# A change to a kernel

A Trainium2 kernel in raw Bass. Each change is traced through the code before it is run; then its result is given, and at the end why.

## The inputs

From the reference program:

~~~python
D_MODEL = 4096
BATCH = 1
SEQ = 256
DEPTH = 2
HEAD_DIM = 128
D_MIX = D_MODEL
BRANCH_WIDTH = D_MIX // 4
GLA_HEADS = BRANCH_WIDTH // HEAD_DIM
GLA_DK = HEAD_DIM // 2
GLA_DV = HEAD_DIM
GLA_RANK = 16
GLA_TAU = 16.0
GLA_CHUNK = 64
SWA_HEADS = BRANCH_WIDTH // HEAD_DIM
SWA_KV_HEADS = SWA_HEADS // 4
SWA_GROUP = SWA_HEADS // SWA_KV_HEADS
SWA_WINDOW = 128
DIFF_HEADS = BRANCH_WIDTH // HEAD_DIM
DIFF_DQK = HEAD_DIM // 2
DIFF_DV = HEAD_DIM
Q_BLOCK = 128
LRU_WIDTH = BRANCH_WIDTH
LRU_BLOCKS = BRANCH_WIDTH // HEAD_DIM
LRU_BLOCK_DIM = LRU_WIDTH // LRU_BLOCKS
LRU_C = 8.0
CONV_WIDTH = 4
NORM_EPS = 1e-6
IN_SPLITS = (
    GLA_HEADS * GLA_DK, GLA_HEADS * GLA_DK, GLA_HEADS * GLA_DV, GLA_RANK,
    SWA_HEADS * HEAD_DIM, SWA_KV_HEADS * HEAD_DIM, SWA_KV_HEADS * HEAD_DIM,
    DIFF_HEADS * 2 * DIFF_DQK, DIFF_HEADS * 2 * DIFF_DQK, DIFF_HEADS * DIFF_DV,
    LRU_WIDTH, D_MIX,
)
D_IN = sum(IN_SPLITS)
kernel_name = 'hybrid_parallel_heads_block'
~~~

The reference program's inputs, by name, type and shape:

~~~text
x: float32 [1, 256, 4096]
norm_w: float32 [2, 4096]
w_in: float32 [2, 4096, 11792]
w_out: float32 [2, 4096, 4096]
gla_w_up: float32 [2, 16, 512]
gla_b_up: float32 [2, 512]
gla_norm_w: float32 [2, 128]
swa_q_norm: float32 [2, 128]
swa_k_norm: float32 [2, 128]
swa_sinks: float32 [2, 8]
diff_q_norm: float32 [2, 64]
diff_k_norm: float32 [2, 64]
diff_lq1: float32 [2, 64]
diff_lk1: float32 [2, 64]
diff_lq2: float32 [2, 64]
diff_lk2: float32 [2, 64]
diff_out_norm: float32 [2, 128]
lru_conv_w: float32 [2, 4, 1024]
lru_conv_b: float32 [2, 1024]
lru_w_r: float32 [2, 8, 128, 128]
lru_b_r: float32 [2, 1024]
lru_w_i: float32 [2, 8, 128, 128]
lru_b_i: float32 [2, 1024]
lru_lambda: float32 [2, 1024]
~~~

## The kernel

This version passes the check below. Parts that the changes do not touch are left out, as marked.

~~~python
import math
from contextlib import ExitStack
import concourse.bass as bass
from concourse import mybir
F32 = mybir.dt.float32
F32R = mybir.dt.float32r
ALU = mybir.AluOpType
ACT = mybir.ActivationFunctionType
AX = mybir.AxisListType
P = 128
def hybrid_trunk(nc, x, norm_w, w_in, w_out, gla_w_up, gla_b_up, gla_norm_w,
                 swa_q_norm, swa_k_norm, swa_sinks, diff_q_norm, diff_k_norm,
                 diff_lq1, diff_lk1, diff_lq2, diff_lk2, diff_out_norm,
                 lru_conv_w, lru_conv_b, lru_w_r, lru_b_r, lru_w_i, lru_b_i, lru_lambda, out):
    DEPTH, D, D_IN = w_in.shape
    SEQ = x.shape[1]
    T = SEQ // P
    KT = D // P
    NC = 512
# ... lines 20 to 24 left out
    BW = D // 4
    DK = 64
# ... lines 27 to 30 left out
    MASKED = 1e30
# ... lines 32 to 38 left out
    J_GQ, J_GK, J_GV, J_SQ, J_RX, J_KV, J_DQ, J_DK, J_DV, J_GATE, J_OUT, CHUNKS = \
        0, 1, 2, (4, 8), (5, 7), 6, 9, 11, 13, 15, 23, 31
    IN_COLS = ([i * NC for i in range(4)] + [C_SWA, C_RX, C_SWA + 2 * NC, C_RX + NC, C_SWA + NC]
               + [C_DIFF + i * NC for i in range(6)] + [C_GATE + i * NC for i in range(8)])
    J_RANK = J_GV
    J_GLA, J_KEYS, J_SWA, J_DIFF = J_GV + 2, J_KV + 1, J_KV + 2, J_GATE + 1
# ... lines 45 to 49 left out
    Q_NORM, Q_LRU, Q_SQ, Q_SK, Q_DQ, Q_DK, Q_LAM, Q_YS, Q_SINK, Q_SLOPE, NQ = \
        0, 32, 104, 105, 106, 107, 108, 112, 144, 152, 160
    ctx = ExitStack()
    with ctx:
        def sb(name, shape, dt=F32):
            return ctx.enter_context(nc.sbuf_tensor(name, shape, dt))
        def sem(name):
            return ctx.enter_context(nc.semaphore(name))
        A = sb("act", [P, KT, 2, SEQ], F32R)
        F = sb("act_T", [P, KT * SEQ])
        YB = sb("mix_Y", [P, T * D])
# ... lines 61 to 71 left out
        par = sb("par", [P, DEPTH, NQ])
# ... lines 73 to 78 left out
        Y = YB[:, 0:6 * BW].rearrange("p (t n) -> p t n", t=T)
        x_in_sb = YB[:, :].rearrange("p (t n) -> p t n", t=T)
        rx = YB[:, 6 * BW:].rearrange("p (h n) -> p h n", h=HEADS)
        gq = F[:, 0:1024].rearrange("p (t n) -> p t n", t=T)
        gk = F[:, 1024:2048].rearrange("p (t n) -> p t n", t=T)
        kT_swa = F[:, 2048:2560]
        skv = F[:, 3072:4096].rearrange("p (t n) -> p t n", t=T)
        dk = F[:, 4096:6144].rearrange("p (t n) -> p t n", t=T)
        dv = F[:, 6144:8192].rearrange("p (t n) -> p t n", t=T)
        def cut(base, size):
            return MIX[:, base:base + size]
# ... lines 90 to 99 stand in the diff
        inv_rms = cut(2560, T * (AR + 1)).rearrange("p (t n) -> p t n", t=T)
        g_aT = MIX[0:AR + 1, 2688:2944]
        g_wup = MIX[0:AR + 1, 3072:3584]
        wa_raw = cut(3584, KT * RANK).rearrange("p (k n) -> p k n", k=KT)
        s_qn, s_qT = cut(0, 256), cut(256, 256)
        s_s, s_p, s_pT = cut(512, 384), cut(896, 384), cut(1280, 384)
        s_sm = small[:, 0:16]
        s_sq = cut(1664, 256)
        k_n = cut(0, 512)
        l_xc = cut(2180, 256)
        l_ri = cut(2436, 512)
        l_t, l_a = F[:, 0:256], F[:, 256:512]
        l_l2, l_l1, l_u = F[:, 512:768], F[:, 768:1024], F[:, 1024:1280]
# ... lines 113 to 119 stand in the diff
        d_w, d_wT = cut(3328, 384), cut(3712, 384)
        d_osq = cut(4096, 256)
        d_sm = small[:, 32:64]
        x_old = cut(0, 1024).rearrange("p (t n) -> p t n", t=T)
        x_new = cut(1024, 1024).rearrange("p (t n) -> p t n", t=T)
        x_sq = cut(2048, 512)
        main = [ctx.enter_context(nc.psum_tensor(f"main{t}", [P, NC], F32)) for t in range(T)]
        M = [ctx.enter_context(nc.psum_tensor(f"mixer{k}", [P, NC], F32)) for k in range(6)]
        norm_in, rows_in = sem("norm_in"), sem("rows_in")
        consts, consts_dve = sem("consts"), sem("consts_dve")
        norm_turned, norm_ready = sem("norm_turned"), sem("norm_ready")
        par_turned, par_chain, par_exp_in, par_exp = sem("par_turned"), sem("par_chain"), sem("par_exp_in"), sem("par_exp")
        w_landed = [sem(f"w_landed{s}") for s in range(RAW)]
        w_hi_ready, w_lo_ready, w_used = sem("w_hi_ready"), sem("w_lo_ready"), sem("w_used")
        a_hi, a_lo = sem("act_hi_ready"), sem("act_lo_ready")
# ... lines 135 to 141 stand in the diff
        G = {n: sem("gla_" + n) for n in
             "logit e l1 min g sums exps dec qkd kst turned U qkT S AT ATcopied ATmasked o sq ssq ln rstd y".split()}
        S = {n: sem("swa_" + n) for n in
             "sq ssq ln rstd qn turned qT scores s max neg p sink den rden pT pTc o y".split()}
        K = {n: sem("swak_" + n) for n in "ssq ln rstd kn turned kT".split()}
        L = {n: sem("lru_" + n) for n in
             "w_landed c0 c1 c2 xc gates r i t a ln1 d ix sf u h".split()}
        DF = {n: sem("diff_" + n) for n in
              "ssq sqk ln rstd qkn turned qkT scores s max neg p rp coef w0 w wT wTc o osq oln orstd y".split()}
        x_in = [sem(f"x_in{i}") for i in range(9)]
        x_T, x_F = sem("x_turned"), sem("x_copied")
        x_sq_dve, x_sq_act = sem("x_squared_dve"), sem("x_squared_act")
        x_loaded, x_added, x_stored = sem("x_loaded"), sem("x_added"), sem("x_stored")
        end_stored = sem("end_stored")
        rs_sum, rs_ln, rs_ready = sem("rs_sum"), sem("rs_ln"), sem("rs_ready")
        block = ctx.enter_context(nc.Block())
        X_PIECES = ((0, NC // 2), (NC // 2, NC // 2)) + tuple((i * NC, NC) for i in range(1, 8))
# ... lines 159 to 168 left out
        def _(sp):
            def weights(layer, j, g):
                n = group(layer, j, g)
                rows = slice(g * KG * P, (g + 1) * KG * P)
                if j < J_OUT:
                    src = w_in[layer, rows, IN_COLS[j]:IN_COLS[j] + NC]
                else:
                    src = w_out[layer, rows, (j - J_OUT) * NC:(j - J_OUT + 1) * NC]
# ... lines 177 to 180 left out
            def x_piece(i):
                base, size = X_PIECES[i]
# ... lines 183 to 208 left out
        def _(pool):
            pool.memset(ident[:, :], 0.0).then_inc(consts, 1)
            pool.wait_ge(consts, 1)
            pool.affine_select(out=ident[:, :], in_=ident[:, :], compare_op=ALU.not_equal, fill=1.0,
                               base=0, pattern=[[-1, P]], channel_multiplier=1).then_inc(consts, 1)
            pool.memset(par[:, :, Q_LAM + 1:Q_YS], 0.0)
            for h in range(HEADS):
                pool.memset(par[:, :, Q_SLOPE + h:Q_SLOPE + h + 1], -2.0 ** -(h + 1.0)).then_inc(consts, 1)
# ... lines 217 to 219 left out
            pool.iota(dist[:, 0:P], pattern=[[-1, P]], base=0, channel_multiplier=1,
                      allow_small_or_imprecise_dtypes=True).then_inc(consts, 1)
            pool.iota(dist[:, P:3 * P], pattern=[[-1, 2 * P]], base=P, channel_multiplier=1,
                      allow_small_or_imprecise_dtypes=True).then_inc(consts, 1)
            pool.wait_ge(consts, 7 + HEADS)
            pool.affine_select(out=tri[:, :], in_=tri[:, :], compare_op=ALU.is_ge, fill=0.0,
                               base=0, pattern=[[1, P]], channel_multiplier=-1).then_inc(consts, 1)
            pool.affine_select(out=suf[:, :], in_=suf[:, :], compare_op=ALU.is_gt, fill=0.0,
                               base=0, pattern=[[-1, P]], channel_multiplier=1).then_inc(consts, 1)
            pool.affine_select(out=dist[:, 0:P], in_=dist[:, 0:P], compare_op=ALU.is_ge, fill=MASKED,
                               base=0, pattern=[[-1, P]], channel_multiplier=1).then_inc(consts, 1)
            pool.affine_select(out=dist[:, P:3 * P], in_=dist[:, P:3 * P], compare_op=ALU.is_ge,
                               fill=MASKED, base=P, pattern=[[-1, 2 * P]],
                               channel_multiplier=1).then_inc(consts, 1)
            pool.wait_ge(consts, 11 + HEADS)
            pool.memset(tri[0:DK, DK:P], 0.0).then_inc(consts, 1)
            pool.memset(suf[DK:P, 0:DK], 0.0).then_inc(consts, 1)
            for c in range(2):
                pool.memset(chunk1[c * DK:(c + 1) * DK, c:c + 1], 1.0 / TAU).then_inc(consts, 1)
            def load_rank(layer):
                for q in range(2):
                    pool.dma_start(g_wup[q * RANK:(q + 1) * RANK, :], gla_w_up[layer, :, :]).then_inc(a_up, 16)
                pool.dma_start(g_wup[AR:AR + 1, :], gla_b_up[layer:layer + 1, :]).then_inc(a_up, 16)
                pool.dma_start(wa_raw, w_in[layer, :, C_A:C_A + RANK].rearrange(
# ... lines 244 to 255 stand in the diff
                    pool.wait_ge(DF["y"], layer * 8 + 8)
                elif f:
                    pool.wait_ge(x_added, f * T)
                src = x if layer == 0 else out
                if layer:
                    pool.wait_ge(x_stored, ((layer - 1) * 8 + i + 1) * 16)
                pool.dma_start(x_old, src[0, :, i * NC:(i + 1) * NC].rearrange("(t p) n -> p t n", p=P)
# ... lines 263 to 268 left out
            def rows(dst, src):
                pool.dma_start(dst, src).then_inc(rows_in, 16)
            r1, r2 = MIX[:, 0:128], MIX[0:76, 128:256]
            rows(r1[64:128, :], lru_conv_w.rearrange("l w (n p) -> (l w n) p", p=P))
            for q, src in enumerate((lru_conv_b, lru_b_r, lru_b_i, lru_lambda)):
                rows(r2[16 * q:16 * q + 16, :], src.rearrange("l (n p) -> (l n) p", p=P))
            for q, src in enumerate((gla_norm_w, swa_q_norm, swa_k_norm, diff_out_norm)):
                rows(r2[64 + 2 * q:66 + 2 * q, :], src)
            for q, src in enumerate((diff_q_norm, diff_k_norm)):
                for c in range(2):
                    rows(r2[72 + 2 * q:74 + 2 * q, c * DK:(c + 1) * DK], src)
            for l in range(DEPTH):
                rows(par[:, l, Q_SINK:Q_SINK + HEADS], swa_sinks[l, :].partition_broadcast(P))
                for q, src in enumerate((diff_lq1, diff_lk1, diff_lq2, diff_lk2)):
                    rows(cut(512 + (4 * l + q) * DK, DK), src[l, :].partition_broadcast(P))
# ... lines 284 to 294 left out
        def _(act):
            def split_hi(layer, stage_of, g):
# ... lines 297 to 302 left out
                base = Q_YS if stage_of else Q_NORM
                for k in range(KG * g, KG * g + KG):
                    ins = act.activation(A[:, k, 0, :], F[:, k * SEQ:(k + 1) * SEQ], ACT.Copy,
                                         scale=par[:, layer, base + k:base + k + 1])
                ins.then_inc(a_hi, 1)
            def split_input_hi(q):
                act.wait_ge(x_T, q + 1)
                for k in range(KG):
                    kt = KG * q + k
                    ins = act.activation(A[:, kt, 0, :], M[2 + q % 4][:, k * SEQ:(k + 1) * SEQ], ACT.Copy,
                                         scale=par[:, 0, Q_NORM + kt:Q_NORM + kt + 1])
                ins.then_inc(a_hi, 1)
            def hi(layer, j, g):
# ... lines 316 to 319 left out
                act.activation(w_hi[:, n % HI, :, :], w_raw[:, n % RAW, :, :],
                               ACT.Copy).then_inc(w_hi_ready, 1)
            def evacuate(layer, j, t, dst, func):
# ... lines 323 to 327 left out
                act.activation(dst[:, t, :], main[t][:, :], func, scale=rstd[:, t:t + 1]).then_inc(main_free, 1)
            def rsqrt(dst, src, n, ln, done, u):
                act.activation(dst, src, ACT.Ln, scale=1.0 / n, bias=eps[:, :]).then_inc(ln, 1)
                act.wait_ge(ln, u)
                act.activation(dst, dst, ACT.Exp, scale=-0.5).then_inc(done, 1)
            def gla(u, g):
                if g == 4:
                    act.wait_ge(G["logit"], u + 1)
                    for t in range(T):
                        ins = act.activation(g_e[:, t * P:(t + 1) * P], M[0][:, t * P:(t + 1) * P], ACT.Abs,
                                             scale=rstd[:, t:t + 1])
                    ins.then_inc(G["e"], 1)
                    act.wait_ge(G["e"], u * 2 + 1)
                    act.activation(g_e, g_e, ACT.Exp, scale=-1.0).then_inc(G["e"], 1)
                    act.wait_ge(G["e"], u * 2 + 2)
                    act.activation(g_l1, g_e, ACT.Ln, bias=one[:, :]).then_inc(G["l1"], 1)
                if g == 6:
                    act.wait_ge(G["sums"], u + 1)
                    if u and u % 4 == 0:
                        act.wait_ge(x_stored, u // 4 * 8 * 16)
                    act.activation(g_eb, M[1][:, 0:256], ACT.Exp)
# ... lines 349 to 362 stand in the diff
                if g == 7:
                    act.wait_ge(K["ssq"], layer + 1)
                    rsqrt(s_sm[:, 4:8], s_sm[:, 0:4], P, K["ln"], K["rstd"], layer + 1)
                if g == 13:
                    act.wait_ge(K["turned"], layer + 1)
                    act.activation(kT_swa, M[2][:, :], ACT.Copy, scale=par[:, layer, Q_SK:Q_SK + 1]).then_inc(K["kT"], 1)
            def swa(layer, i, g):
                u = layer * 8 + i
                if g == 1:
                    act.wait_ge(S["ssq"], u + 1)
                    rsqrt(s_sm[:, 2:4], s_sm[:, 0:2], P, S["ln"], S["rstd"], u + 1)
                if g == 7:
                    act.wait_ge(S["turned"], u + 1)
                    act.activation(s_qT, M[0][:, 0:256], ACT.Copy, scale=par[:, layer, Q_SQ:Q_SQ + 1]).then_inc(S["qT"], 1)
                if g == 10:
# ... lines 378 to 382 left out
                    act.activation(s_sm[:, 10:12], s_sm[:, 6:8], ACT.Exp,
                                   bias=par[:, layer, Q_SINK + i:Q_SINK + i + 1]).then_inc(S["sink"], 1)
            def lru(layer, i, g):
                u = layer * 8 + i
                def p(q):
                    return par[:, layer, Q_LRU + 8 * q + i:Q_LRU + 8 * q + i + 1]
# ... lines 389 to 397 left out
                if g == 11:
                    act.wait_ge(L["r"], u + 1)
                    act.activation(l_t, l_ri[:, 0:256], ACT.Tanh, scale=p(7), bias=tiny[:, :]).then_inc(L["t"], 1)
                    act.preload_act_table_set("natural_log_exp_and_others")
                    act.activation(l_a, l_ri[:, 0:256], ACT.Exp, scale=p(8)).then_inc(L["a"], 1)
                if g == 12:
                    act.wait_ge(L["t"], u + 1)
                    act.activation(l_l2, l_t, ACT.Ln, scale=2.0)
                    act.activation(l_l1, l_t, ACT.Ln, bias=one[:, :]).then_inc(L["ln1"], 1)
                if g == 13:
                    act.wait_ge(L["d"], u + 1)
                    act.activation(l_l2, l_l2, ACT.Exp, scale=0.5).then_inc(L["sf"], 1)
            def diff(layer, head, s):
                u = layer * 8 + head
                col = 2 * BW + head * P
                if s == "norm":
                    act.wait_ge(DF["ssq"], u + 1)
# ... lines 415 to 423 stand in the diff
                    for c in range(2):
                        b = c * 384
# ... lines 426 to 430 left out
                if s == "out":
                    act.wait_ge(DF["o"], u + 1)
                    for t in range(T):
                        ins = act.activation(d_osq[:, t * P:(t + 1) * P], M[4][:, t * P:(t + 1) * P], ACT.Square,
# ... lines 435 to 439 left out
                    for t in range(T):
                        ins = act.activation(Y[:, t, col:col + P], M[4][:, t * P:(t + 1) * P], ACT.Copy,
                                             scale=small[:, 28 + t:29 + t])
                    ins.then_inc(DF["y"], 1)
            def gate_out(layer, i, g, hooks=(8, 10)):
                if g in hooks and i < 6:
                    half = hooks.index(g)
                    act.wait_ge(gate_T, layer * 16 + i * 2 + half + 1)
                    base = i * 1024 + half * 512
                    act.activation(F[:, base:base + 512], M[5][:, :], ACT.Copy).then_inc(gate_F, 1)
            def copy_rx(layer, i, half, bank):
                act.wait_ge(rx_T, layer * 4 + i * 2 + half + 1)
                h = 4 * i + 2 * half
                act.activation(rx[:, h:h + 2, :], M[bank][:, :].rearrange("p (h n) -> p h n", h=2),
                               ACT.Copy).then_inc(rx_F, 1)
# ... lines 455 to 461 left out
            def copy_x(layer, i, half):
                f = layer * 8 + i
                act.wait_ge(x_T, NG + f * 2 + half + 1)
                base = i * 1024 + half * 512
                act.activation(F[:, base:base + 512], M[half][:, :], ACT.Copy).then_inc(x_F, 1)
# ... lines 467 to 493 left out
            def project(layer, j, t):
# ... lines 495 to 501 left out
                elif done < J_GV + 2:
                    base = (done - J_GV) * NC
                    evacuate(layer, done, t, Y[:, :, base:base + NC], ACT.Copy)
                elif done in J_SQ:
                    base = J_SQ.index(done) * NC + BW
# ... lines 507 to 519 left out
                elif done < J_DK:
                    base = (done - J_DQ) * NC + 2 * BW
                    evacuate(layer, done, t, Y[:, :, base:base + NC], ACT.Copy)
                elif done < J_DV:
                    base = (done - J_DK) * NC
                    evacuate(layer, done, t, dk[:, :, base:base + NC], ACT.Copy)
                elif done < J_GATE:
                    base = (done - J_DV) * NC
# ... lines 528 to 543 left out
            for layer in range(DEPTH):
                for j in range(CHUNKS):
                    for g in range(NG):
# ... lines 547 to 556 left out
                        if j == 1 and layer == 0 and g in (7, 9):
# ... lines 558 to 560 left out
                            else:
                                act.activation(cut(1600, 16), cut(1600, 16), ACT.Exp, scale=-1.0).then_inc(par_exp, 1)
                        if j == J_RANK - 1 and g == 12:
                            act.wait_ge(wa_landed, layer * 16 + 16)
                            act.activation(wa[:, :, 0:RANK], wa_raw, ACT.Copy).then_inc(wa_hi_ready, 1)
                        if j == J_RANK + 1 and g == 3:
                            act.wait_ge(a_sum, layer + 1)
                            act.activation(g_aT, M[1][0:AR + 1, 0:256], ACT.Copy).then_inc(a_copied, 1)
                        if J_GLA <= j < J_GLA + 4:
# ... lines 570 to 576 stand in the diff
                            copy_rx(layer, 1, (6, 13).index(g), 4)
                        if J_SWA <= j < J_SWA + 8:
                            swa(layer, j - J_SWA, g)
# ... lines 580 to 602 left out
        def _(dve):
            def split_lo(layer, stage_of, g):
                dve.wait_ge(a_hi, split_at(layer, stage_of, g))
                base = Q_YS if stage_of else Q_NORM
# ... lines 607 to 611 left out
            def split_input_lo(q):
                dve.wait_ge(a_hi, q + 1)
                for k in range(KG):
                    kt = KG * q + k
                    ins = dve.scalar_tensor_tensor(
                        out=A[:, kt, 1, :], in0=M[2 + q % 4][:, k * SEQ:(k + 1) * SEQ],
                        scalar=par[:, 0, Q_NORM + kt:Q_NORM + kt + 1],
# ... lines 619 to 627 left out
            def v3(a):
                return a.rearrange("p (t n) -> p t n", t=T)
            def gla(layer, i, g):
                u = layer * 4 + i
                vcol = i * 2 * P
# ... lines 633 to 641 left out
                if g == 6:
                    dve.wait_ge(G["exps"], u + 1)
                    dve.wait_ge(main_free, evacuated(layer, J_GV + 1))
                    q = gq[:, :, i * P:(i + 1) * P]
                    k = gk[:, :, i * P:(i + 1) * P]
# ... lines 647 to 676 stand in the diff
                                      ALU.add).then_inc(G["ssq"], 1)
# ... lines 678 to 685 stand in the diff
                if g == 5:
                    dve.wait_ge(main_free, evacuated(layer, J_KV))
                    dve.wait_ge(G["g"], layer * 4 + 4)
                    for t in range(T):
                        for h in range(2):
                            b = 2 * h + t
                            k = skv[:, t, h * P:(h + 1) * P]
                            ins = dve.tensor_tensor_reduce(k_n[:, b * P:(b + 1) * P], k, k, 1.0, 0.0, ALU.mult, ALU.add,
# ... lines 694 to 703 left out
            def swa(layer, i, g):
                u = layer * 8 + i
                col = i * P + BW
                if g == 0:
                    q = Y[:, :, col:col + P]
                    sq = v3(s_sq)
                    dve.tensor_tensor(sq, q, q, ALU.mult).then_inc(S["sq"], 1)
                    dve.wait_ge(S["sq"], u + 1)
                    dve.tensor_reduce(s_sm[:, 0:2], sq, AX.X, ALU.add).then_inc(S["ssq"], 1)
# ... lines 713 to 718 left out
                if g == 9:
                    dve.wait_ge(S["scores"], u + 1)
                    dve.scalar_tensor_tensor(out=s_s, in0=dist_swa[:, :], scalar=par[:, layer, Q_SLOPE + i:Q_SLOPE + i + 1],
                                             in1=M[1][:, 0:384], op0=ALU.mult, op1=ALU.add).then_inc(S["s"], 1)
# ... lines 723 to 728 left out
                if g == 11:
                    dve.wait_ge(S["sink"], u + 1)
                    dve.tensor_tensor(s_sm[:, 12:14], s_sm[:, 8:10], s_sm[:, 10:12], ALU.add).then_inc(S["den"], 1)
# ... lines 732 to 743 left out
            def lru(layer, i, g):
# ... lines 745 to 747 left out
                if g == 3:
                    dve.wait_ge(rx_F, layer * 4 + i // 2 + 1)
                    dve.tensor_scalar(l_xc, rx[:, i, :], p(3), p(4), ALU.mult, ALU.add).then_inc(L["c0"], 1)
                    for q, (prev, done) in ((2, ("c0", "c1")), (1, ("c1", "c2")), (0, ("c2", "xc"))):
                        dve.wait_ge(L[prev], u + 1)
                        dve.scalar_tensor_tensor(out=l_xc[:, 3 - q:SEQ], in0=rx[:, i, 0:SEQ - 3 + q], scalar=p(q),
                                                 in1=l_xc[:, 3 - q:SEQ], op0=ALU.mult, op1=ALU.add).then_inc(L[done], 1)
# ... lines 755 to 759 left out
                if g == 13:
# ... lines 761 to 765 left out
                    dve.tensor_tensor_scan(rx[:, i, :], l_a, l_u, 0.0, ALU.mult, ALU.add).then_inc(L["h"], 1)
            def gate_mult_h(layer, i, g, hooks=(7, 9)):
                if g in hooks and i >= 6:
                    half = hooks.index(g)
                    dve.wait_ge(gate_T, layer * 16 + i * 2 + half + 1)
                    base = i * 1024 + half * 512
# ... lines 772 to 775 left out
            def diff(layer, head, s):
# ... lines 777 to 779 left out
                if s == "sq":
                    dve.wait_ge(main_free, evacuated(layer, J_DK + 1))
                    dve.tensor_tensor(v3(d_sq[:, 0:256]), q, q, ALU.mult)
                    dve.tensor_tensor(v3(d_sq[:, 256:512]), k, k, ALU.mult).then_inc(DF["sqk"], 1)
                    dve.wait_ge(DF["sqk"], u + 1)
                    dve.tensor_reduce(d_sm[:, 0:8], d_sq.rearrange("p (k n) -> p k n", k=8), AX.X,
                                      ALU.add).then_inc(DF["ssq"], 1)
# ... lines 787 to 808 left out
                if s == "w":
# ... lines 810 to 823 left out
                    dve.scalar_tensor_tensor(out=d_w[:, P:384], in0=d_p[:, 512:768], scalar=d_sm[:, 27:28],
                                             in1=d_w[:, P:384], op0=ALU.mult, op1=ALU.add).then_inc(DF["w"], 1)
# ... lines 826 to 832 left out
            def add_x(layer, i):
# ... lines 834 to 840 left out
                for t in range(T):
# ... lines 842 to 845 left out
                    dve.tensor_tensor(x_new[:, t, :], x_old[:, t, :], main[t][:, :], ALU.add).then_inc(main_free, 1)
                    dve.wait_ge(main_free, n * T + t + 1)
                    dve.sem_inc(x_added, 1)
            def x_rms(layer):
# ... lines 850 to 852 left out
                dve.tensor_reduce(small[:, 30:32], ssq[:, :, :], AX.X, ALU.add).then_inc(rs_sum, 1)
# ... lines 854 to 897 left out
            def parameters(g):
# ... lines 899 to 960 left out
                if g == 15:
                    dve.wait_ge(consts, 15 + HEADS)
                    link(dve.tensor_scalar(dist_swa[:, :], dist[:, :], float(P), MASKED, ALU.is_ge, ALU.mult))
# ... lines 964 to 968 left out
            dve.tensor_copy(par[:, :, Q_NORM:Q_NORM + KT], M[0][:, 0:64].rearrange("p (l k) -> p l k", l=2)
# ... lines 970 to 973 left out
            for layer in range(DEPTH):
                for j in range(CHUNKS):
                    for g in range(NG):
# ... lines 977 to 987 left out
                            rank_lo(layer)
                        if j == J_RANK + 1 and g == 4:
# ... lines 990 to 999 stand in the diff
                            swa_keys(layer, g)
                        if J_SWA <= j < J_SWA + 8:
                            swa(layer, j - J_SWA, g)
                            lru(layer, j - J_SWA, g)
                        if j == J_DIFF - 1:
# ... lines 1005 to 1012 stand in the diff
                        if J_GATE < j <= J_OUT:
                            gate_mult_h(layer, j - J_GATE - 1, g)
                        if J_DIFF <= j < J_DIFF + 4:
# ... lines 1016 to 1018 left out
                            if g in (3, 5):
                                diff(layer, i * 2 + 1, "sq" if g == 3 else "norm")
                            if g in (13, 15) and i < 3:
                                diff(layer, i * 2 + 2, "sq" if g == 13 else "norm")
# ... lines 1023 to 1032 left out
        def _(pe):
            def mm(out_, lhsT, rhs, start, stop):
                return pe.matmul(out_, lhsT, rhs, start=start, stop=stop, skip_group_check=True)
# ... lines 1036 to 1087 left out
            def turn_rx(layer, i, half, bank):
                pe.wait_ge(rx_out, layer * 2 + i + 1)
                if i == 0:
                    pe.wait_ge(G["S"], (layer * 4 + J_RX[0] + 1 - J_GLA) * 3 + 3)
# ... lines 1092 to 1099 left out
            def gla(layer, i, g):
                u = layer * 4 + i
                vcol = i * 2 * P
                if g == 1:
# ... lines 1104 to 1106 left out
                    for t in range(T):
                        ins = mm(M[0][:, t * P:(t + 1) * P], g_aT[:, t * P:(t + 1) * P],
                                 g_wup[:, i * P:(i + 1) * P], t == 0, True)
                    ins.then_inc(G["logit"], 1)
                if g == 3:
# ... lines 1112 to 1116 left out
                    for t in range(T):
                        mm(M[1][:, t * P:(t + 1) * P], tri[:, :], g_g[:, t * P:(t + 1) * P], t == 0, True)
                        mm(M[1][:, 256 + t * P:256 + (t + 1) * P], suf[:, :], g_g[:, t * P:(t + 1) * P], False, True)
                        ins = mm(M[2][:, 2 * t:2 * t + 2], g_g[:, t * P:(t + 1) * P], chunk1[:, :], t == 0, True)
                    ins.then_inc(G["sums"], 1)
                if g == 6:
                    pe.wait_ge(G["qkd"], u + 1)
                    for t in range(T):
                        pe.transpose(M[3][:, t * P:(t + 1) * P], g_qd[:, t * P:(t + 1) * P], ident[:, :])
# ... lines 1126 to 1159 stand in the diff
                u = layer * 8 + i
                kv = (i // 4) * 256
# ... lines 1162 to 1166 left out
                if g == 5:
                    pe.wait_ge(K["kT"], layer + 1)
                    pe.wait_ge(S["qT"], u + 1)
                    mm(M[1][:, 0:P], s_qT[:, 0:P], kT_swa[:, kv:kv + P], True, True)
                    mm(M[1][:, P:3 * P], s_qT[:, P:2 * P], kT_swa[:, kv:kv + 2 * P], False, True).then_inc(S["scores"], 1)
# ... lines 1172 to 1176 left out
                if g == 11:
# ... lines 1178 to 1181 left out
                    mm(M[3][:, 0:P], s_pT[:, 0:P], skv[:, 0, vc:vc + P], True, True)
                    mm(M[3][:, P:2 * P], s_pT[:, P:2 * P], skv[:, 0, vc:vc + P], False, False)
                    mm(M[3][:, P:2 * P], s_pT[:, 2 * P:3 * P], skv[:, 1, vc:vc + P], False, True).then_inc(S["o"], 1)
            def lru(layer, i, g):
                u = layer * 8 + i
                if g == 6:
# ... lines 1188 to 1191 left out
                    mm(M[5][:, 0:256], l_w[:, 0, :], l_xc, True, True)
                    mm(M[5][:, 256:512], l_w[:, 1, :], l_xc, False, True).then_inc(L["gates"], 1)
            def diff(layer, head, s):
# ... lines 1195 to 1200 left out
                        ins = pe.transpose(M[0][:, 256 + t * P:256 + (t + 1) * P], d_kn[:, t * P:(t + 1) * P],
                                           ident[:, :])
                    ins.then_inc(DF["turned"], 1)
# ... lines 1204 to 1211 stand in the diff
                    for b in range(3):
                        ins = pe.transpose(M[3][:, b * P:(b + 1) * P], d_w[:, b * P:(b + 1) * P], ident[:, :])
                    ins.then_inc(DF["wT"], 1)
                if s == "o":
# ... lines 1216 to 1219 left out
                    mm(M[4][:, 0:P], d_wT[:, 0:P], dv[:, 0, hcol:hcol + P], True, True)
                    mm(M[4][:, P:2 * P], d_wT[:, P:2 * P], dv[:, 0, hcol:hcol + P], False, False)
                    mm(M[4][:, P:2 * P], d_wT[:, 2 * P:3 * P], dv[:, 1, hcol:hcol + P], False, True).then_inc(DF["o"], 1)
# ... lines 1223 to 1243 left out
            for layer in range(DEPTH):
                for j in range(CHUNKS):
                    for g in range(NG):
# ... lines 1247 to 1257 left out
                        if j == 1 and layer == 0 and g == 0:
                            pe.wait_ge(rows_in, N_ROWS * 16)
                            pe.transpose(M[2][:, 0:P], MIX[:, 0:P], ident[:, :])
# ... lines 1261 to 1267 stand in the diff
                            turn_rx(layer, 1, (4, 10).index(g), 4)
                        if j == J_KEYS and g == 10:
                            pe.wait_ge(K["kn"], layer + 1)
                            pe.wait_ge(G["dec"], layer * 4 + 4)
                            for b in range(4):
                                ins = pe.transpose(M[2][:, b * P:(b + 1) * P], k_n[:, b * P:(b + 1) * P], ident[:, :])
                            ins.then_inc(K["turned"], 1)
# ... lines 1275 to 1303 left out
~~~

## The check

Each version is built for the chip and then run in the instruction-level simulator with its race detector on. The run must end, and the outputs must be finite and agree with the reference within bounds. A version can fail by a data race, a semaphore race, a deadlock, NaN or inf, wrong values, a read of memory that it has not written, or a refusal by the build. The simulator fills memory that was never written with NaN and refuses most reads of bytes that still belong to an earlier tile.

## Change 1, to the kernel above

~~~diff
--- before.py
+++ after.py
@@ -90,10 +90,10 @@
         g_e, g_l1, g_g = cut(0, 256), cut(256, 256), cut(512, 256)
         g_eb, g_enb, g_es = cut(768, 256), cut(1024, 256), cut(1280, 256)
         g_qd, g_kd = cut(1536, 256), cut(1792, 256)
-        g_ks = F[:, 4096:4608].rearrange("p (t c n) -> p t c n", t=T, c=2)
-        g_q0, g_q1, g_kT = F[:, 4608:4864], F[:, 4864:5120], F[:, 5120:5376]
+        g_ks = F[:, 4096:4352].rearrange("p (t n) -> p t n", t=T)
+        g_qT, g_kT = F[:, 4608:4864], F[:, 4864:5120]
         g_S = F[:, 5376:5888].rearrange("p (k n) -> p k n", k=4)
-        g_AT = F[:, 5888:6400]
+        g_AT = F[:, 5888:6400].rearrange("p (t h n) -> p t h n", t=T, h=2)
         g_dec = F[:, 6400:6404]
         g_rs = F[:, 6404:6412]
         g_sq = cut(2048, 512)
@@ -113,7 +113,7 @@
         l_w = F[:, 2560:2816].rearrange("p (r n) -> p r n", r=2)
         d_sq = cut(0, 512)
         d_qn, d_kn = cut(512, 256), cut(768, 256)
-        d_q = (cut(1024, 256), cut(1280, 256))
+        d_qT = cut(1024, 256)
         d_kT = cut(1536, 256)
         d_s = cut(1792, 768)
         d_p = cut(2560, 768)
@@ -135,7 +135,7 @@
         main0_ready, main_free = sem("main0_ready"), sem("main_free")
         wa_landed, wa_hi_ready, wa_lo_ready = sem("wa_landed"), sem("wa_hi_ready"), sem("wa_lo_ready")
         gate_mult, gate_T, gate_F = sem("gate_mult"), sem("gate_turned"), sem("gate_ready")
-        gla_zero, diff_zero = sem("gla_zero"), sem("diff_zero")
+        gla_zero = sem("gla_zero")
         rx_out, rx_T, rx_F = sem("rx_out"), sem("rx_turned"), sem("rx_copied")
         a_sum, a_copied, a_ready, a_up = sem("a_summed"), sem("a_copied"), sem("a_ready"), sem("a_up")
         inv_zero, inv_ready = sem("inv_zero"), sem("inv_ready")
@@ -244,12 +244,12 @@
                     "(k p) n -> p k n", p=P)).then_inc(wa_landed, 16)
             def mask_intra(layer, i):
                 u = layer * 4 + i
-                AT = g_AT.rearrange("p (u i) -> p u i", u=4)
                 pool.wait_ge(G["ATcopied"], u + 1)
-                pool.affine_select(out=AT, in_=AT, compare_op=ALU.is_ge, fill=0.0, base=0,
-                                   pattern=[[0, 4], [1, P]], channel_multiplier=-1).then_inc(G["ATmasked"], 1)
-                pool.wait_ge(G["ATmasked"], u * 2 + 1)
-                pool.memset(AT[0:DK, :, DK:P], 0.0).then_inc(G["ATmasked"], 1)
+                for c in range(2):
+                    r = slice(c * DK, (c + 1) * DK)
+                    AT = g_AT[r, :, :, c * DK:(c + 1) * DK].rearrange("p t h n -> p (t h) n")
+                    pool.affine_select(out=AT, in_=AT, compare_op=ALU.is_ge, fill=0.0, base=0,
+                                       pattern=[[0, 4], [1, DK]], channel_multiplier=-1).then_inc(G["ATmasked"], 1)
             def load_x(layer, i):
                 f = layer * 8 + i
                 if i == 0:
@@ -349,14 +349,14 @@
                     act.activation(g_enb, M[1][:, 0:256], ACT.Exp, scale=-1.0)
                     act.activation(g_es, M[1][:, 256:512], ACT.Exp).then_inc(G["exps"], 1)
                     act.activation(g_dec, M[2][:, 0:4], ACT.Exp).then_inc(G["dec"], 1)
-                if g == 10:
+                if g == 8:
                     act.wait_ge(G["turned"], u + 1)
-                    act.activation(g_q0[0:DK, :], M[3][0:DK, 0:256], ACT.Copy)
-                    act.activation(g_q1[DK:P, :], M[3][DK:P, 0:256], ACT.Copy)
-                    act.activation(g_kT, M[3][:, 256:512], ACT.Copy).then_inc(G["qkT"], 1)
+                    act.activation(F[:, 4608:5120], M[3][:, :], ACT.Copy).then_inc(G["qkT"], 1)
                 if g == 15:
                     act.wait_ge(G["o"], u + 1)
-                    act.activation(g_sq, M[1][:, :], ACT.Square).then_inc(G["sq"], 1)
+                    for h in range(2):
+                        ins = act.activation(g_sq[:, h * 256:(h + 1) * 256], M[1 + 2 * h][:, 0:256], ACT.Square)
+                    ins.then_inc(G["sq"], 1)
                     act.wait_ge(G["ssq"], u + 1)
                     rsqrt(g_rs[:, 4:8], g_rs[:, 0:4], P, G["ln"], G["rstd"], u + 1)
             def swa_keys(layer, g):
@@ -415,9 +415,7 @@
                     rsqrt(d_sm[:, 8:16], d_sm[:, 0:8], DK, DF["ln"], DF["rstd"], u + 1)
                 if s == "turned":
                     act.wait_ge(DF["turned"], u + 1)
-                    act.wait_ge(diff_zero, layer + 1)
-                    act.activation(d_q[0][0:DK, :], M[0][0:DK, 0:256], ACT.Copy, scale=par[0:DK, layer, Q_DQ:Q_DQ + 1])
-                    act.activation(d_q[1][DK:P, :], M[0][DK:P, 0:256], ACT.Copy, scale=par[DK:P, layer, Q_DQ:Q_DQ + 1])
+                    act.activation(d_qT, M[0][:, 0:256], ACT.Copy, scale=par[:, layer, Q_DQ:Q_DQ + 1])
                     act.activation(d_kT, M[0][:, 256:512], ACT.Copy, scale=par[:, layer, Q_DK:Q_DK + 1]).then_inc(DF["qkT"], 1)
                 if s == "exp":
                     act.wait_ge(DF["neg"], u + 1)
@@ -570,7 +568,7 @@
                             gla(layer * 4 + j - J_GLA, g)
                         if j == J_KEYS:
                             swa_keys(layer, g)
-                        if j == J_RX[0] + 1 and g == 13:
+                        if j == J_RX[0] + 2 and g == 2:
                             copy_rx(layer, 0, 0, 4)
                             copy_rx(layer, 0, 1, 5)
                         if j == J_RX[1] + 1 and g in (6, 13):
@@ -647,30 +645,27 @@
                     dve.scalar_tensor_tensor(out=v3(g_qd), in0=q, scalar=DK ** -0.5, in1=v3(g_eb),
                                              op0=ALU.mult, op1=ALU.mult)
                     dve.tensor_tensor(v3(g_kd), k, v3(g_enb), ALU.mult).then_inc(G["qkd"], 1)
-                    for c in range(2):
-                        r = slice(c * DK, (c + 1) * DK)
-                        ins = dve.tensor_tensor(g_ks[r, :, c, :], gk[r, :, i * P:(i + 1) * P],
-                                                v3(g_es)[r, :, :], ALU.mult)
-                    ins.then_inc(G["kst"], 1)
-                if g == 10:
+                    dve.tensor_tensor(g_ks, k, v3(g_es), ALU.mult).then_inc(G["kst"], 1)
+                if g == 11:
                     dve.wait_ge(G["U"], u + 1)
                     dve.wait_ge(G["dec"], u + 1)
-                    for c, (bank, off) in enumerate(((4, 0), (4, 256), (5, 0))):
-                        if c:
-                            dve.wait_ge(G["S"], u * 3 + c)
-                        for h in range(2):
-                            r = slice(h * DK, (h + 1) * DK)
-                            src = M[bank][r, off + h * P:off + (h + 1) * P]
-                            if c == 0:
-                                ins = dve.tensor_copy(g_S[r, 1, :], src)
-                            else:
-                                ins = dve.scalar_tensor_tensor(out=g_S[r, c + 1, :], in0=g_S[r, c, :],
-                                                               scalar=g_dec[r, c:c + 1], in1=src,
-                                                               op0=ALU.mult, op1=ALU.add)
+                    for k, (bank, off) in enumerate(((4, 0), (5, 0), (4, P))):
+                        src = M[bank][:, off:off + P]
+                        if k == 0:
+                            ins = dve.tensor_copy(g_S[:, 1, :], src)
+                        else:
+                            dve.wait_ge(G["S"], u * 3 + k)
+                            ins = dve.scalar_tensor_tensor(out=g_S[:, k + 1, :], in0=g_S[:, k, :],
+                                                           scalar=g_dec[:, k:k + 1], in1=src,
+                                                           op0=ALU.mult, op1=ALU.add)
                         ins.then_inc(G["S"], 1)
-                if g == 11:
                     dve.wait_ge(G["AT"], u + 1)
-                    dve.tensor_copy(g_AT, M[0][:, :]).then_inc(G["ATcopied"], 1)
+                    for h in range(2):
+                        for c in range(2):
+                            r = slice(c * DK, (c + 1) * DK)
+                            ins = dve.tensor_copy(g_AT[r, :, h, c * DK:(c + 1) * DK],
+                                                  M[2 * h][r, 0:P].rearrange("p (t n) -> p t n", t=T))
+                    ins.then_inc(G["ATcopied"], 1)
                 if g == 15:
                     dve.wait_ge(G["sq"], u + 1)
                     dve.tensor_reduce(g_rs[:, 0:4], g_sq.rearrange("p (k n) -> p k n", k=4), AX.X,
@@ -678,8 +673,9 @@
                     dve.wait_ge(G["rstd"], u + 1)
                     for t in range(T):
                         for h in range(2):
-                            b = (2 * t + h)
-                            ins = dve.tensor_scalar(Y[:, t, vcol + h * P:vcol + (h + 1) * P], M[1][:, b * P:(b + 1) * P],
+                            b = 2 * h + t
+                            ins = dve.tensor_scalar(Y[:, t, vcol + h * P:vcol + (h + 1) * P],
+                                                    M[1 + 2 * h][:, t * P:(t + 1) * P],
                                                     g_rs[:, 4 + b:5 + b], None, ALU.mult)
                     ins.then_inc(G["y"], 1)
             def swa_keys(layer, g):
@@ -990,10 +986,7 @@
                             dve.wait_ge(a_copied, layer + 1)
                             dve.tensor_tensor(g_aT[0:AR, :], g_aT[0:AR, :], M[1][0:AR, 256:512], ALU.add).then_inc(a_ready, 1)
                         if j == J_GLA - 1 and g == 8:
-                            dve.memset(g_ks, 0.0)
-                            dve.memset(g_q0, 0.0)
-                            dve.memset(g_q1, 0.0)
-                            dve.memset(g_S[:, 0, :], 0.0).then_inc(gla_zero, 1)
+                            dve.memset(F[:, 5888:6400], 0.0).then_inc(gla_zero, 1)
                         if J_GLA <= j < J_GLA + 4:
                             gla(layer, j - J_GLA, g)
                         if j == J_KEYS:
@@ -1005,8 +998,6 @@
                             if g == 13:
                                 diff(layer, 0, "sq")
                             if g == 15:
-                                dve.memset(d_q[0], 0.0)
-                                dve.memset(d_q[1], 0.0).then_inc(diff_zero, 1)
                                 diff(layer, 0, "norm")
                         if J_GATE < j <= J_GATE + 6 and g == 2:
                             gate_mult_y(layer, j - J_GATE - 1)
@@ -1126,34 +1117,38 @@
                         ins = pe.transpose(M[3][:, 256 + t * P:256 + (t + 1) * P], g_kd[:, t * P:(t + 1) * P],
                                            ident[:, :])
                     ins.then_inc(G["turned"], 1)
+                if g == 9:
                     pe.wait_ge(G["kst"], u + 1)
                     if i == 3:
                         pe.wait_ge(rx_F, layer * 4 + 2)
-                    for bank, off, t, c in ((4, 0, 0, 0), (4, 256, 0, 1), (5, 0, 1, 0)):
-                        ins = mm(M[bank][:, off:off + 256], g_ks[:, t, c, :], Y[:, t, vcol:vcol + 2 * P], off == 0, True)
+                    for t, c in ((0, 0), (0, 1), (1, 0)):
+                        r = slice(c * DK, (c + 1) * DK)
+                        for h in range(2):
+                            ins = mm(M[4 + c][h * DK:(h + 1) * DK, t * P:(t + 1) * P], g_ks[r, t, h * DK:(h + 1) * DK],
+                                     Y[r, t, vcol + h * P:vcol + (h + 1) * P], t == 0, True)
                     ins.then_inc(G["U"], 1)
-                if g == 8:
                     pe.wait_ge(G["qkT"], u + 1)
-                    for t in range(T):
+                    pe.wait_ge(G["dec"], u + 1)
+                    for t in range(T):
+                        for c in range(2):
+                            tok = slice(t * P + c * DK, t * P + (c + 1) * DK)
+                            for h in range(2):
+                                r = slice(h * DK, (h + 1) * DK)
+                                ins = mm(M[2 * h][c * DK:(c + 1) * DK, t * DK:(t + 1) * DK], g_kT[r, tok], g_qT[r, tok],
+                                         t == 0, True)
+                    ins.then_inc(G["AT"], 1)
+                if g == 13:
+                    pe.wait_ge(G["S"], u * 3 + 3)
+                    for k in (2, 1, 3):
+                        t, c = divmod(k, 2)
+                        tok = slice(t * P + c * DK, t * P + (c + 1) * DK)
                         for h in range(2):
-                            b = 2 * t + h
-                            ins = mm(M[0][:, b * P:(b + 1) * P], g_kT[:, t * P:(t + 1) * P],
-                                     (g_q0, g_q1)[h][:, t * P:(t + 1) * P], b == 0, True)
-                    ins.then_inc(G["AT"], 1)
-                if g == 11:
-                    pe.wait_ge(G["S"], u * 3 + 3)
-                    for c in range(2):
-                        r = slice(c * DK, (c + 1) * DK)
-                        for t in range(T):
-                            for h in range(2):
-                                b = 2 * t + h
-                                mm(M[1][r, b * P:(b + 1) * P], (g_q0, g_q1)[h][:, t * P + c * DK:t * P + (c + 1) * DK],
-                                   g_S[:, 2 * t + c, :], b == 0, False)
+                            r = slice(h * DK, (h + 1) * DK)
+                            mm(M[1 + 2 * h][c * DK:(c + 1) * DK, t * P:(t + 1) * P], g_qT[r, tok], g_S[r, k, :], k < 3, False)
                     pe.wait_ge(G["ATmasked"], u * 2 + 2)
                     for t in range(T):
                         for h in range(2):
-                            b = 2 * t + h
-                            ins = mm(M[1][:, b * P:(b + 1) * P], g_AT[:, b * P:(b + 1) * P],
+                            ins = mm(M[1 + 2 * h][:, t * P:(t + 1) * P], g_AT[:, t, h, :],
                                      Y[:, t, vcol + h * P:vcol + (h + 1) * P], False, True)
                     ins.then_inc(G["o"], 1)
             def swa(layer, i, g):
@@ -1204,8 +1199,11 @@
                 if s == "scores":
                     pe.wait_ge(DF["qkT"], u + 1)
                     for c in range(2):
-                        mm(M[1 + c][:, 0:P], d_q[c][:, 0:P], d_kT[:, 0:P], True, True)
-                        ins = mm(M[1 + c][:, P:3 * P], d_q[c][:, P:2 * P], d_kT, False, True)
+                        r = slice(c * DK, (c + 1) * DK)
+                        mm(M[1 + c][:, 0:P], d_qT[r, 0:P], d_kT[r, 0:P], True, True)
+                    for c in range(2):
+                        r = slice(c * DK, (c + 1) * DK)
+                        ins = mm(M[1 + c][:, P:3 * P], d_qT[r, P:2 * P], d_kT[r, :], False, True)
                     ins.then_inc(DF["scores"], 1)
                 if s == "wT":
                     pe.wait_ge(DF["w"], u + 1)
@@ -1261,7 +1259,7 @@
                             pe.transpose(M[3][:, 0:76], MIX[0:76, P:2 * P], ident[0:76, 0:76]).then_inc(par_turned, 1)
                         if J_GLA <= j < J_GLA + 4:
                             gla(layer, j - J_GLA, g)
-                        if j == J_RX[0] + 1 and g == 11:
+                        if j == J_RX[0] + 1 and g == 14:
                             turn_rx(layer, 0, 0, 4)
                             turn_rx(layer, 0, 1, 5)
                         if j == J_RX[1] + 1 and g in (4, 10):
~~~

### Trace

1. Diff by hunk.
 - `g_ks` becomes one 256-wide area. `g_q0/g_q1` become `g_qT` at F 4608:4864, and `g_kT` moves to 4864:5120. `g_AT` (F 5888:6400) becomes 4-D.
 - `d_q` becomes `d_qT`; `diff_zero` goes.
 - Pool `mask_intra`: two diagonal-block selects.
 - ACT: one copy M[3]→F 4608:5120 at g 8; squares from M[1] and M[3]; one diff q copy; `copy_rx` moves to j = 7, g 2.
 - DVE: `g_ks` in one multiply; S from banks 4, 5, 4; `g_AT` copied from M[0] and M[2] at g 11; y from M[1] and M[3]; the memset now covers `g_AT`.
 - PE: U and AT at g 9, o at g 13, 64-row matmuls; diff scores by row slices; `turn_rx` at g 14.

2. Does U hold the right state per chunk? `(0,0),(0,1),(1,0)` write M[4] cols 0:128, M[5] cols 0:128 and M[4] cols 128:256, for heads on rows 0:64 and 64:128. DVE reads (4,0), (5,0), (4,P), scaling by `g_dec` columns 1 and 2, which are chunks 1 and 2. These match. Contraction rows follow c and so does the bank, so different row tiles never share a bank.

3. Do the written bits in M[1]/M[3] work for o? Order k = 2, 1, 3. k=2 starts rows 0:64, cols 128:256. k=1 starts rows 64:128, cols 0:128. k=3 has start False on rows 64:128, cols 128:256, where k=1's start has cleared the bits, so it overwrites. The PSUM page of the Trainium skill gives clearing per bank and 32-partition quadrant, which agrees. Chunk 0 (rows 0:64, cols 0:128) has no state term; its bits are clear, so the AT matmul overwrites there and adds elsewhere. The sums are right. Row tile h writes bank 1+2h only.

4. AT: M[2h] rows c·64, cols t·64, start on t = 0 in each row half. Copies go to `g_AT[r, :, h, c*DK:...]`; the off-diagonal blocks come from the memset of F 5888:6400 and no copy or mask touches them. Two mask increments per unit still meet `u * 2 + 2`. Both selects keep query ≥ key if the channel index counts from the slice; the Trainium skill does not say. Nothing printed contradicts it.

5. Normaliser: `g_sq[:, h*256:...]` gives sums at b = 2h+t, and y uses 4+b with M[1+2h], cols t·128. Consistent. Scores of `diff`: c selects rows and bank 1+c, first start True, second False in the same bank. Consistent; the zeroed halves are no longer needed.

6. Reuse across units. M[3] is overwritten by o at g 13, after PE waited `G["qkT"]` at g 9, so ACT's copy is done. M[1]'s exps were read before `kst`, which PE also awaited. M[2]'s dec is covered by the new `pe.wait_ge(G["dec"], u + 1)`. For unit u+1, PE has passed `ATmasked` of u, hence ATcopied, before writing M[0] or M[2]. `g_ks`, `g_S`, `g_AT` are rewritten only behind `U` or `AT` of the next unit, issued after PE's older reads. For M[1], the waits ahead of g 3 are left out; the old code also needed y of the prior unit there, and the same wait covers M[3] at g 6.

7. rx: PE at j = 6, g 14 waits `G["S"]` for (layer·4+2)·3+3, unit 2's last increment, made by DVE at j = 6, g 11. The AT copy does not touch banks 4 or 5. ACT copies at j = 7, g 2; PE at j = 7, g 9 waits `rx_F >= layer*4+2` before unit 3's U. No cycle: PE at j = 6, g 14 needs nothing that ACT issues after j = 7, g 2 in the printed lines.

8. Who else uses M[2], the bank that AT newly occupies? J_KV = 6, so J_KEYS = 7; J_GLA = 4, so j = 7 is also GLA unit 3. In that chunk PE runs `if j == J_KEYS and g == 10:`, waits `K["kn"] >= layer+1` and `G["dec"] >= layer*4+4`, then transposes four blocks over all 512 columns of M[2]. Unit 3's AT matmuls wrote M[2] cols 0:128 one hook earlier, at g 9. DVE reads them at g 11: `dve.tensor_copy(g_AT[r, :, h, ...], M[2 * h][r, 0:P]...)` with h = 1.
 - Does `G["dec"]` order it? No; dec is ACT's exponential at g 6, before AT is written.
 - Does PE wait for ATcopied or ATmasked first? `ATmasked` is awaited only at g 13, after g 10.
 - Does `K["kn"]` order it? Only if DVE produces kn after its g 11 copy. The hook is in left-out lines 694-703. Printed evidence: ssq is DVE g 5, rstd ACT g 7, PE's turn g 10. The passing code's separate `G["dec"]` wait on PE would be redundant had kn followed DVE's g 10 hook, which itself waits dec for unit 3. By the printed hooks kn likely stands ahead of g 10, and hence ahead of the AT copy at g 11.

9. Following it for layer 0, u = 3: PE g 9 increments AT to 4. DVE then has to reach g 11, wait U = 4, and run three chained S steps before copying M[0] and M[2]. PE, with kn = 1 and dec = 4 already met, is free to transpose keys into M[2] at g 10. The PE write and the DVE read share the bank, all quadrants and cols 0:128, with nothing ordering them. The PSUM page warns that a TensorE write beside a VectorE read of one bank and quadrant collides. The old code read AT from M[0] alone and had only dec in M[2], which its wait covered.

10. After the keys: ACT reads M[2] for kT at g 13 after `K["turned"]`; swa's use of M[1] and M[3] follows DVE's y through qn in DVE order. These close.

11. Weighing: arithmetic, bits and row-tile banks hold. The fault is the unordered reuse of M[2] in chunk 7, present on every schedule unless kn's unseen hook sits after DVE's AT copy, against which the printed hooks speak. The race detector would be expected to report it before values are compared. The forecast is a data race on PSUM.

Verdict before the run: it fails with a data race (chance of passing: 19 in 100).

### Result

The version failed with a data race.

~~~text
PsumBankConflict: PSUM bank conflict (core 0): DVE READ(mixer2) and the earlier PE WRITE(mixer2) both use PSUM bank 4, partitions 0-31, and nothing orders them: the earlier instruction is PE instruction #1724 and engine DVE is only synchronized with PE instructions through #1708.
Prior Instruction I-13643 :  PE Matmult out=[dt.float32@mixer2_set+384:[[512, 128], [1, 128]]] in=[dt.float32@ident_set:[[128, 128], [1, 128]], dt.float32@mix_set+384:[[4352, 128], [1, 128]]] start_tensor_calc=True stop_tensor_calc=True is_transpose=True tile_size=(128, 128) tile_position=(0, 0)  update:S[swak_turned]++1
Current Instruction I-7443 : DVE TensorCopy out=[dt.float32@act_T_set+6016:[[8192, 64], [256, 2], [1, 64]]] in=[dt.float32@mixer2_set:[[512, 64], [1, 128]]] 
~~~

## Trying a fix

Steps 8 and 9 found it: PE #1724 is the key transpose b = 3 (`mixer2_set+384`); I-7443 is the h = 1, c = 0 copy to 6016 = 5888 + 128, synchronized with PE only through #1708. The transposes need `G["ATcopied"]` for unit 3; hook 11 matches DVE's.

~~~diff
--- before.py
+++ after.py
@@ -1265,7 +1265,8 @@
                         if j == J_RX[1] + 1 and g in (4, 10):
                             turn_rx(layer, 1, (4, 10).index(g), 4)
-                        if j == J_KEYS and g == 10:
+                        if j == J_KEYS and g == 11:
                             pe.wait_ge(K["kn"], layer + 1)
                             pe.wait_ge(G["dec"], layer * 4 + 4)
+                            pe.wait_ge(G["ATcopied"], layer * 4 + 4)
                             for b in range(4):
                                 ins = pe.transpose(M[2][:, b * P:(b + 1) * P], k_n[:, b * P:(b + 1) * P], ident[:, :])
~~~

`ATcopied` rises once per unit, on the last of the four copies, so layer * 4 + 4 orders every read of `M[2]` before the transposes. The copy needs only what PE issued by g 9. ACT's g 13 wait on `K["turned"]` is two hooks after PE's g 11, the spacing of `G["turned"]`. The new risks are a cycle through left-out weight waits and a later fault, such as the mask or row tiles, that this one hid; passing remains more likely. Chance of passing: 76 in 100.

The patched version passed the check.

The passing run confirms that waiting for `G["ATcopied"]` before the key transposes is enough, and that the new order makes no deadlock; it was not run on a chip. The patch cures the fault. It gives up only the transposes' freedom to run at g 10, beside unit 3's `g_AT` copy. Moving the hook to g 11 was not tested apart from the wait, so its need is not proven. That the left-out weight waits allow it was a guess.

## Why change 1 failed

The rule that decides is the message's, and the PSUM page of the Trainium skill agrees: a VectorE read and a TensorE write of one bank and quadrant must be ordered. Before the change `g_AT` was read from `M[0]`, and GLA's use of `M[2]` was the `g_dec` input, covered by the `dec` wait. A chip could be harmed: a collision, or key data read as scores from columns 0:128.

The trace in hindsight. Steps 8 and 9 decided it, with the true pair and bank. Step 6 is false where it says "`g_ks`, `g_S`, `g_AT` are rewritten only behind `U` or `AT` of the next unit". `g_ks` is rewritten at DVE's g 6, ahead of the next unit's `U`; DVE's wait for this unit's `U` at g 11 protects it. Step 8's placing of `kn` rested on left-out lines and on the guess that the `dec` wait was not redundant; the result bears out that nothing put the transposes behind the copy. Step 6 on M[1]'s waits and step 10 on qn also rested on left-out lines. Step 4's doubt about the mask's channel index is settled for the simulator by the patched version. No second fault showed.

To carry over. When a change moves a product into another PSUM bank, list every other user of that bank in each chunk where the phases overlap. Check that each of them is ordered, before or after, against the new writes and the new reads, since a wait that covered the bank's old content need not cover the new.
